# A change to a kernel

A Trainium2 kernel in raw Bass. Each change is traced through the code before it is run; then its result is given, and at the end why.

## The inputs

From the reference program:

~~~python
D_MODEL = 1024
BATCH = 1
SEQ = 1024
DEPTH = 1
CHUNK = 64
HEAD_DIM = 64
A_HEADS = 8
A_KV_HEADS = 2
A_GROUP = A_HEADS // A_KV_HEADS
A_WINDOW = 128
A_WIN_CHUNKS = A_WINDOW // CHUNK
REL_BUCKETS = 32
REL_MAX_DIST = 128
B_HEADS = 4
B_KEY_DIM = 64
B_VAL_DIM = 64
C_HEADS = 4
C_HEAD_DIM = 64
C_GROUPS = 2
C_STATE = 64
C_CONV = 4
D_HEADS = 4
D_QBLOCK = 128
N_BRANCH = 4
A_Q_W = A_HEADS * HEAD_DIM
A_KV_W = A_KV_HEADS * HEAD_DIM
B_K_W = B_HEADS * B_KEY_DIM
B_V_W = B_HEADS * B_VAL_DIM
C_INNER = C_HEADS * C_HEAD_DIM
C_BC_W = C_GROUPS * C_STATE
C_CONV_DIM = C_INNER + 2 * C_BC_W
D_W = D_HEADS * HEAD_DIM
IN_SPLITS = (A_Q_W, A_KV_W, A_KV_W, B_K_W, B_K_W, B_V_W, B_V_W, C_INNER, C_CONV_DIM, C_HEADS, D_W, D_W, D_W, D_HEADS, N_BRANCH * D_MODEL)
D_IN = sum(IN_SPLITS)
N_EXPERTS = 64
N_EXPERT_GROUPS = 8
TOPK_GROUPS = 4
TOP_K = 6
EXPERT_FF = 256
SHARED_FF = 256
ROUTED_SCALE = 2.5
MOE_BLOCK = 128
MOE_BLOCKS_PER_STEP = 8
DEEPNORM_ALPHA = (2.0 * DEPTH) ** 0.25
~~~

The reference program's inputs, by name, type and shape:

~~~text
x: float32 [1, 1024, 1024]
ln_in_g: float32 [1024]
ln_in_b: float32 [1024]
w_in: float32 [1, 1024, 7432]
a_sinks: float32 [1, 8]
rel_bias: float32 [32, 8]
b_lower_bounds: float32 [1, 256]
b_norm_w: float32 [1, 256]
c_conv_w: float32 [1, 4, 512]
c_conv_b: float32 [1, 512]
c_dt_bias: float32 [1, 4]
c_a_log: float32 [1, 4]
c_d_skip: float32 [1, 4]
c_norm_w: float32 [1, 256]
d_f_bias: float32 [1, 4]
w_br_a: float32 [1, 512, 1024]
w_br_b: float32 [1, 256, 1024]
w_br_c: float32 [1, 256, 1024]
w_br_d: float32 [1, 256, 1024]
w_out: float32 [1, 1024, 1024]
ln1_g: float32 [1, 1024]
ln1_b: float32 [1, 1024]
w_router: float32 [1, 1024, 64]
router_bias: float32 [1, 64]
w_exp_gate: float32 [1, 64, 1024, 256]
w_exp_up: float32 [1, 64, 1024, 256]
w_exp_down: float32 [1, 64, 256, 1024]
w_sh_gate: float32 [1, 1024, 256]
w_sh_up: float32 [1, 1024, 256]
w_sh_down: float32 [1, 256, 1024]
ln2_g: float32 [1, 1024]
ln2_b: float32 [1, 1024]
~~~

## The kernel

This version passes the check below. Parts that the changes do not touch are left out, as marked.

~~~python
from contextlib import ExitStack
import numpy as np
import concourse.bass as bass
from concourse import mybir
F32 = mybir.dt.float32
BF16 = mybir.dt.bfloat16
U32 = mybir.dt.uint32
I32 = mybir.dt.int32
ALU = mybir.AluOpType
ACT = mybir.ActivationFunctionType
AX = mybir.AxisListType
P = 128
D = 1024
T = 1024
KT = D // P
NT = T // P
HALF = 512
HD = 64
# ... lines 19 to 22 left out
NE, TOPK, GROUPS, TOPG = 64, 6, 8, 4
# ... lines 24 to 30 left out
SPILLED = GATES_A + GATES_B + GATES_C + GATES_D
# ... lines 32 to 39 left out
R2 = R1 + 8192
R3 = R2 + 8192
WK = R3 + 6400
ARENA = WK + 5400
# ... lines 44 to 48 left out
def bcast(ap, shape):
    return ap.to_broadcast(shape)
def setup(nc, ctx, ins):
    g = Shared()
    g.nc, g.ctx, g.ins = nc, ctx, ins
    def sb(name, shape, dt=F32):
        return ctx.enter_context(nc.sbuf_tensor(name, shape, dt))
# ... lines 56 to 58 left out
    def sem(name):
        stage_sems.append(keep(name))
        return stage_sems[-1]
# ... lines 62 to 65 left out
    g.sb, g.sem, g.keep, g.release = sb, sem, keep, release
    g.arena = sb("arena", [P, ARENA])
    def region(at, *dims):
        n = int(np.prod(dims))
        assert at + n <= ARENA
        names = "abcd"[:len(dims)]
        ap = g.arena[:, at:at + n]
        if len(dims) == 1:
            return ap
        kw = {c: d for c, d in zip(names, dims)}
        return ap.rearrange(f"p ({' '.join(names)}) -> p {' '.join(names)}", **kw)
    g.region = region
    g.bank = ctx.enter_context(nc.psum_tensor("banks", [P, 8, HALF], F32))
    g.hT = region(HT0, KT, T)
    g.yT = region(YT0, 10, T)
    g.wslot = [region(W0 + i * SLOT, KT, 256) for i in range(2)]
    g.qA = region(R1, A_PAIRS, T)
    g.kA = region(R1 + 4096, 2, HD + T)
    g.vA = region(R1 + 4096 + 2 * (HD + T), NT, P)
    g.qB = region(R2, 2, T)
    g.fB = region(R2 + 2048, 2, T)
    g.igB = region(R2 + 4096, NT, 512)
    g.cX = region(R3, 4, T + 3)
    g.zC = region(R3 + 4 * (T + 3), NT, 256)
    g.qD = region(R1, 2, T)
# ... lines 91 to 98 stand in the diff
    g.dskip = sb("dskip", [P, 4])
    g.rowbias, g.rowlog = sb("rowbias", [8, 1]), sb("rowlog", [8, 1])
    g.lbB = sb("lbB", [P, 2])
    g.normB, g.normC = sb("normB", [P, 2]), sb("normC", [P, 2])
    g.convw, g.convb = sb("convw", [P, 4, 4]), sb("convb", [P, 4])
    g.relb, g.onehot = sb("relb", [32, A_HEADS]), region(YT0 + 9 * T, 256)[0:32]
    g.index, g.list, g.flag = sb("index", [P, 4, 2], U32), sb("list", [P, 4, 3]), sb("flag", [P, 2])
    g.row_to = sb("row_to", [P, 2], U32)
    g.relwide = region(WK + 3584, A_HEADS, P)[0:32]
    g.const_ready, g.params = keep("const_ready"), keep("params")
# ... lines 109 to 111 left out
def plan_slots(g):
    w = g.ins["w_in"][0].rearrange("(k p) n -> p k n", p=P)
    S = []
    def slot(pieces, units):
        S.append(Slot(pieces=[(at, w[:, :, c:c + n]) for at, c, n in pieces], units=units))
# ... lines 117 to 128 left out
    slot([(0, CDT, 4), (4, DF, 4)], fm(lambda act, h, bank: [(g.rows[:, h * HALF:(h + 1) * HALF], bank)], 0, 8))
# ... lines 130 to 144 left out
    g.S = S
    g.slots_a = len(S)
    gate_slots(g, 0, GATES_A)
    g.slots_b = len(S)
    slot(whole(DQ), fm(plain(g.qD[:, 0, :])) + fm(plain(g.qD[:, 1, :]), P))
    slot(whole(DK), fm(halves(g.kD[:, 0], 0)) + fm(halves(g.kD[:, 1], 0), P))
    slot(whole(DV), tm(wide(g.vD, 0), 0, 256, 2))
    gate_slots(g, GATES_A, GATES_A + GATES_B)
    g.slots_c = len(S)
    gate_slots(g, GATES_A + GATES_B, GATES_A + GATES_B + GATES_C)
    g.slots_d = len(S)
    gate_slots(g, GATES_A + GATES_B + GATES_C, SPILLED)
    g.slots_merge = len(S)
    gate_slots(g, SPILLED, KT // 2 * 4)
    g.U = [(n, u) for n, s in enumerate(S) for u in s.units]
    g.first_unit = [sum(len(s.units) for s in S[:n]) for n in range(len(S) + 1)]
# ... lines 161 to 164 left out
def gate_slots(g, first, last):
    w = g.ins["w_in"][0].rearrange("(k p) n -> p k n", p=P)
    for q in range(first, last):
        jj, b = divmod(q, 4)
        c = GATE + b * D + jj * 256
        g.S.append(Slot(pieces=[(0, w[:, :, c:c + 256])],
# ... lines 171 to 174 left out
    for at, src in g.S[n].pieces:
# ... lines 176 to 184 left out
    n, (kind, col, width, at, _) = g.U[u]
# ... lines 186 to 189 left out
    w, bank = g.wslot[n % 2], proj_bank(g, u, banks)
    if kind == "fm":
        mm = pe.matmul(bank[0:width], w[:, q, col:col + width], g.hT[:, q, at * HALF:(at + 1) * HALF],
                       start=(q == 0), stop=(q == KT - 1))
# ... lines 194 to 203 left out
    n, (kind, col, width, at, place) = g.U[u]
    act.wait_ge(g.proj_ready, u + 1)
    bank = proj_bank(g, u, banks)
# ... lines 207 to 209 left out
def filler(g, pe, first_slot, last_slot):
    parts = [(u, q) for u in range(g.first_unit[first_slot], g.first_unit[last_slot]) for q in range(KT)]
    def fill(n=None):
        n = len(parts) if n is None else n
        for u, q in parts[:n]:
            project_part(g, pe, u, q, (6, 7))
        del parts[:n]
# ... lines 217 to 223 left out
def stager(g, act, first_slot, last_slot, staging):
    units = list(range(g.first_unit[first_slot], g.first_unit[last_slot]))
    done = [0]
    def stage(n=None):
        n = len(units) if n is None else min(n, len(units))
        for u in units[done[0]:n]:
            stage_gate(g, act, u, staging)
        done[0] = max(done[0], n)
    return stage
# ... lines 233 to 241 left out
def norm_in(g):
    nc, sem, bank = g.nc, g.sem, g.bank
    x = g.region(YT0, NT, D)
    stats, mv = g.sb("stats0", [P, NT, 2, 6]), g.sb("mv0", [P, NT, 2])
    rstd = g.sb("rstd0", [P, NT])
    relval = g.region(WK + A_HEADS * WIN, A_HEADS, 256)
    skew = nc.dram_tensor("skew", [P * A_HEADS * 256], F32, kind="Internal").ap()
    g.biasA = g.region(WK, A_HEADS, WIN)
    stat_done, mean_done, var_eps, std_done, rstd_done = map(sem, (
        "stat_done", "mean_done", "var_eps", "std_done", "rstd_done"))
    x_in = [sem(f"x_in{m}") for m in range(NT)]
    x_normed, xT_ready, xT_read = sem("x_normed"), sem("xT_ready"), [sem("xT_read0"), sem("xT_read1")]
    zeroed, rel_wide, rel_ready, rel_read, rel_stored, bias_in = map(sem, (
        "zeroed", "rel_wide", "rel_ready", "rel_read", "rel_stored", "bias_in"))
    xt = g.ins["x"][0].rearrange("(m p) d -> m p d", p=P)
    with nc.Block() as block:
# ... lines 258 to 283 left out
            sp.dma_start(skew.rearrange("(p n) -> p n", p=P),
                         relval.rearrange("p a b -> p (a b)")).then_inc(rel_stored, 16)
            sp.wait_ge(rel_stored, 16)
            wide = A_HEADS * 256
            view = bass.AP(tensor=skew.tensor, offset=63, ap=[[wide - 1, P], [256, A_HEADS], [1, WIN]])
            sp.dma_start(g.biasA, view).then_inc(bias_in, 16)
            sp.wait_ge(bias_in, 16)
        @block.gpsimd
        def _(pool):
# ... lines 293 to 299 stand in the diff
                               pattern=[[1, P]], channel_multiplier=-1).then_inc(g.const_ready, 1)
            pool.affine_select(out=g.neg_above[:], in_=g.neg_above[:], compare_op=ALU.is_ge, fill=NEG, base=0,
                               pattern=[[-1, P]], channel_multiplier=1).then_inc(g.const_ready, 1)
        @block.scalar
        def _(act):
            def turned(h):
                for k in range(0, KT, 2):
                    i = h * KT + k
                    act.wait_ge(xT_ready, i + 1)
# ... lines 309 to 322 left out
        def _(dve):
# ... lines 324 to 352 left out
            dve.tensor_copy(g.relwide, bcast(g.relb[:].unsqueeze(2), [32, A_HEADS, P])).then_inc(rel_wide, 1)
            turned(0)
            normalize(1)
            turned(1)
        @block.tensor
        def _(pe):
            def bias_rows():
                pe.wait_ge(rel_wide, 1)
                for h in range(A_HEADS):
                    mm = pe.matmul(bank[:, 4 + h // 2, (h % 2) * 256:(h % 2 + 1) * 256],
# ... lines 363 to 369 stand in the diff
                pe.wait_ge(x_normed, 4 * (h + 1))
                for k in range(KT):
                    i = h * KT + k
                    if i >= 4:
                        pe.wait_ge(xT_read[i % 2], (i - 4) // 2 + 1)
                    for m in range(4):
                        mm = pe.transpose(bank[:, i % 4, m * P:(m + 1) * P],
                                          x[:, 4 * h + m, k * P:(k + 1) * P], g.ident[:])
                    mm.then_inc(xT_ready, 1)
def project(g):
# ... lines 380 to 382 left out
    zero_pad = g.sem("zero_pad")
    with g.nc.Block() as block:
        @block.sync
        def _(sp):
            for n in range(2, g.slots_a + 2):
                load_slot(g, sp, n)
        @block.gpsimd
        def _(pool):
            pool.memset(g.kA[:, :, 0:HD], 0.0).then_inc(zero_pad, 1)
            pool.memset(g.cX[:, :, 0:3], 0.0).then_inc(zero_pad, 1)
            pool.wait_ge(zero_pad, 2)
            pool.memset(g.kA[HD:P, 0, HD:], 0.0).then_inc(zero_pad, 1)
            pool.wait_ge(zero_pad, 3)
            pool.memset(g.kA[0:HD, 1, HD:], 0.0).then_inc(zero_pad, 1)
        @block.tensor
        def _(pe):
            for u in range(n_units):
                project_unit(g, pe, u, banks)
        @block.scalar
        def _(act):
            for u in range(n_units):
                read_unit(g, act, u, banks)
def mix_a(g):
    nc, sem, bank = g.nc, g.sem, g.bank
    probs = [g.region(WK + 1536 + 512 * i, 2, 256) for i in range(2)]
    probsT = [g.region(WK + 2560 + 512 * i, 2, 2, P) for i in range(2)]
    y = g.region(WK + 3584, A_HEADS * HD)
    maxA, negA = g.sb("maxA", [P, NT, 2, 4]), g.sb("negA", [P, NT, 2, 4])
    sumA, sinkA = g.sb("sumA", [P, NT, 2, 4]), g.sb("sinkA", [P, NT, 2, 4])
    N = NT * 4
    staging = g.region(WK + 4864, HALF)
    (scores, rowmax, negmax, probs_done, pT_ready, pT_read, pv_done, sink_gap, sink_exp, den_done, rden,
     y_done, yT_ready, yT_read, masked) = [sem("a_" + n) for n in (
         "scores", "rowmax", "negmax", "probs", "pT_ready", "pT_read", "pv", "sink_gap", "sink_exp", "den",
# ... lines 417 to 419 left out
    def read_yT(act, m):
        act.wait_ge(yT_ready, m + 1)
        act.activation(g.yT[:, 0:4, m * P:(m + 1) * P], bank[:, 4 + m % 2, :].rearrange("p (c n) -> p c n", c=4),
                       ACT.Copy).then_inc(yT_read, 1)
    with nc.Block() as block:
        @block.sync
        def _(sp):
            spill_gates(g, sp, g.slots_a, g.slots_b, staging)
        @block.gpsimd
        def _(pool):
            for b in range(2):
                pool.memset(probs[b], 0.0).then_inc(masked, 1)
            pool.wait_ge(masked, 2)
            pool.memset(g.biasA[0:HD, :, P:WIN], 8 * NEG).then_inc(masked, 1)
            pool.wait_ge(masked, 3)
            pool.memset(g.biasA[HD:P, :, 0:HD], 8 * NEG).then_inc(masked, 1)
        @block.tensor
        def _(pe):
# ... lines 438 to 470 left out
            fill = filler(g, pe, g.slots_a, g.slots_b)
# ... lines 472 to 532 left out
        def _(act):
            stage = stager(g, act, g.slots_a, g.slots_b, staging)
# ... lines 535 to 552 left out
def mix_b(g):
    nc, sem, bank = g.nc, g.sem, g.bank
    N = 2 * NT
# ... lines 556 to 558 left out
    at = WK + 2048
# ... lines 560 to 571 left out
    zeroed = g.sem("zero_kd")
    (lb0, lb1, lb2, lb3, sig, gate, keyed, floored, logged, scanned, cleared, gap, gap_min, gap_exp, kf, qg, qg_min,
     qg_exp, qz_done, expb_done, qdec_done, klast, kdec_done, att_ready, att_read, att_cut, kT_ready, kT_read, o_ready,
     o_read, u_ready, st_done, gt, silu1, silu2, sqd, ssd, sse, ssq, ssr, n1, n2, yT_ready, yT_read) = [
        sem("b_" + n) for n in (
# ... lines 577 to 590 left out
    def cut(pool, u):
        pool.wait_ge(att_read, u + 1)
        pool.affine_select(out=att[u % 2], in_=att[u % 2], compare_op=ALU.is_ge, fill=0.0, base=0,
                           pattern=[[0, 2], [1, P]], channel_multiplier=-1).then_inc(att_cut, 1)
    with nc.Block() as block:
        @block.sync
        def _(sp):
            spill_gates(g, sp, g.slots_b, g.slots_c, staging)
        @block.gpsimd
        def _(pool):
            pool.memset(g.kD[HD:P, :, 0, :], 0.0).then_inc(zeroed, 1)
            pool.wait_ge(zeroed, 1)
            pool.memset(g.kD[0:HD, :, 1, :], 0.0).then_inc(zeroed, 1)
            pool.wait_ge(zeroed, 2)
# ... lines 605 to 610 left out
            for u in range(N):
# ... lines 612 to 616 left out
                pool.tensor_tensor(gapsb[u % 2], bcast(mids(j, m).unsqueeze(2), [P, NSUB, P]),
                                   bcast(b.unsqueeze(1), [P, NSUB, P]), ALU.subtract).then_inc(gap, 1)
# ... lines 619 to 622 left out
        def _(act):
# ... lines 624 to 663 left out
            act.wait_ge(kdec_done, N)
# ... lines 665 to 676 left out
        def _(dve):
# ... lines 678 to 701 left out
            for u in range(N):
# ... lines 703 to 707 left out
                dve.tensor_tensor(qgap, b.rearrange("p (i s) -> p i s", i=NSUB),
                                  bcast(mids(j, m).unsqueeze(2), [P, NSUB, SUB]), ALU.subtract).then_inc(qg, 1)
# ... lines 710 to 714 left out
                dve.tensor_tensor(gapsb[k], gapsb[k], bcast(kk.unsqueeze(1), [P, NSUB, P]), ALU.mult).then_inc(kf, 1)
# ... lines 716 to 736 left out
            dve.wait_ge(kf, N)
# ... lines 738 to 753 left out
            for m in range(NT):
                o = o_all[:, m, :].rearrange("p (h n) -> p h n", h=4)
                dve.tensor_tensor(o, o, bcast(ss[:, m, :].unsqueeze(2), [P, 4, HD]), ALU.mult).then_inc(n1, 1)
        @block.tensor
        def _(pe):
            fill = filler(g, pe, g.slots_b, g.slots_c)
# ... lines 760 to 772 left out
            def turn_key(u):
# ... lines 774 to 776 left out
                pe.transpose(bank[:, 2, 0:P], kdec, g.ident[:]).then_inc(kT_ready, 1)
            def outputs(u):
# ... lines 779 to 785 left out
                pe.matmul(out, qdec, state[:, j].rearrange("p h n -> p (h n)"), start=True, stop=True,
                          skip_group_check=True)
# ... lines 788 to 817 left out
def mix_c(g):
    nc, sem, bank = g.nc, g.sem, g.bank
# ... lines 820 to 823 left out
    at = WK
# ... lines 825 to 835 left out
    sel, sel2 = g.region(at + 4096, 4, P)[0:8], g.region(at + 4608, 2, P)[0:8]
# ... lines 837 to 842 left out
    s = {n: sem("c_" + n) for n in names}
# ... lines 844 to 848 left out
    with nc.Block() as block:
        @block.sync
        def _(sp):
            spill_gates(g, sp, g.slots_c, g.slots_d, staging)
        @block.gpsimd
        def _(pool):
            pool.memset(keep, 1.0).then_inc(s["keepd"], 1)
            pool.wait_ge(s["keepd"], 1)
            pool.memset(keep[0:4, 0:T:P], 0.0).then_inc(s["keepd"], 1)
            pool.memset(state, 0.0).then_inc(s["clear"], 1)
            pool.wait_ge(s["silu"], 3)
            pool.wait_ge(s["clear"], 1)
            pool.memset(cz, 0.0).then_inc(s["clear"], 1)
            for m in range(NT):
                pool.wait_ge(s["tmr"], m + 1)
                if m:
                    pool.wait_ge(s["yr"], m)
                pool.tensor_tensor(skip.rearrange("p (h n) -> p h n", h=4),
                                   tm[:, 0:256].rearrange("p (h n) -> p h n", h=4),
                                   bcast(g.dskip[:].unsqueeze(2), [P, 4, HD]), ALU.mult).then_inc(s["skip"], 1)
        @block.scalar
        def _(act):
            stage = stager(g, act, g.slots_c, g.slots_d, staging)
            act.activation(neglog[:], g.rowlog[:], ACT.Exp).then_inc(s["nl"], 1)
            act.wait_ge(s["z1"], 1)
            act.activation(ab, g.rows[:], ACT.Abs).then_inc(s["z2"], 1)
# ... lines 875 to 913 left out
            for m in range(NT):
                act.wait_ge(s["yT"], m + 1)
# ... lines 916 to 918 left out
                ins.then_inc(s["yTr"], 1)
            stage()
        @block.vector
        def _(dve):
# ... lines 923 to 926 left out
            dve.tensor_scalar(g.rows[:], g.rows[:], g.rowbias[:], neg_row, ALU.add, ALU.mult).then_inc(s["z1"], 1)
# ... lines 928 to 939 left out
            dve.tensor_copy(sel, bcast(g.ident[0:8, 0:4].unsqueeze(2), [8, 4, P])).then_inc(s["sel"], 1)
            dve.tensor_copy(sel2[:, :, 0:HD], bcast(g.ident[0:8, 0:2].unsqueeze(2), [8, 2, HD])).then_inc(s["sel"], 1)
            dve.tensor_copy(sel2[:, :, HD:P], bcast(g.ident[0:8, 2:4].unsqueeze(2), [8, 2, HD])).then_inc(s["sel"], 1)
# ... lines 943 to 961 left out
            for m in range(NT):
# ... lines 963 to 966 left out
                dve.tensor_tensor(xdt.rearrange("p (h n) -> p h n", h=4),
                                  tm[:, 0:256].rearrange("p (h n) -> p h n", h=4),
                                  bcast(cols[:, m, 0, 0:4].unsqueeze(2), [P, 4, HD]), ALU.mult).then_inc(s["xdt"], 1)
                dve.wait_ge(s["E"], 4 * (m + 1))
                dve.wait_ge(s["CB"], m + 1)
                dve.tensor_tensor(att.rearrange("p (a r) n -> p a r n", a=2),
                                  E.rearrange("p (a r) n -> p a r n", a=2),
                                  bcast(bank[:, 3, 0:256].rearrange("p (a n) -> p a n", a=2).unsqueeze(2),
                                        [P, 2, 2, P]), ALU.mult).then_inc(s["att"], 1)
                dve.wait_ge(s["eb"], m + 1)
                dve.tensor_tensor(cdec, eb, bcast(tile(xc[:, 3, :], m).unsqueeze(1), [P, 2, P]),
# ... lines 978 to 981 left out
                dve.tensor_tensor(xdec.rearrange("p (h n) -> p h n", h=4), xdt.rearrange("p (h n) -> p h n", h=4),
                                  bcast(E[:, :, P - 1:P], [P, 4, HD]), ALU.mult).then_inc(s["xdec"], 1)
# ... lines 984 to 1010 left out
            for m in range(NT):
                o = o_all[:, m, :].rearrange("p (h n) -> p h n", h=2)
                dve.tensor_tensor(o, o, bcast(ss[:, m, :].unsqueeze(2), [P, 2, P]), ALU.mult).then_inc(s["n1"], 1)
        @block.tensor
        def _(pe):
            fill = filler(g, pe, g.slots_c, g.slots_d)
            fill(22)
            pe.wait_ge(s["summed"], 1)
            for m in range(NT):
                pe.transpose(bank[:, 5, 16 * m:16 * m + 8], tile(sp_rows, m), g.ident[0:8, 0:8])
                mm = pe.transpose(bank[:, 5, 16 * m + 8:16 * m + 16], tile(dec_rows, m), g.ident[0:8, 0:8])
            mm.then_inc(s["colsT"], 1)
            fill(14)
            pe.wait_ge(s["sel"], 3)
            pe.wait_ge(s["colsr"], 2)
            pe.wait_ge(s["silu"], 4)
            pe.wait_ge(s["cpad"], 2)
            for m in range(NT):
                if m:
                    pe.wait_ge(s["tmr"], m)
                for i in range(3):
                    mm = pe.transpose(bank[:, 0, i * P:(i + 1) * P], tile(xc[:, i, :], m), g.ident[:])
# ... lines 1033 to 1039 stand in the diff
                                   start=False, stop=True, skip_group_check=True)
                mm.then_inc(s["rowsb"], 1)
                if m:
                    pe.wait_ge(s["eb"], m)
                for r in range(2):
                    mm = pe.matmul(bank[:, 2, r * P:(r + 1) * P], sel2[:, r, :], tile(dec_rows, m),
                                   start=True, stop=True)
                mm.then_inc(s["eb0"], 1)
                fill(2)
# ... lines 1049 to 1052 left out
                fill(3)
# ... lines 1054 to 1060 left out
                for r in range(2):
                    pe.matmul(y[:, r::2, :], cdec[:, r, :], state[:, r::2, :],
                              start=(r == 0), stop=True, skip_group_check=True)
                pe.wait_ge(s["att"], m + 1)
                pe.wait_ge(s["xdt"], m + 1)
                for h in range(4):
                    mm = pe.matmul(y[:, h, :], att[:, h, :], xdt[:, h * HD:(h + 1) * HD],
                                   start=False, stop=True, skip_group_check=True)
                mm.then_inc(s["y"], 1)
                fill(3)
                pe.wait_ge(s["xdec"], m + 1)
                pe.matmul(bank[:, 5, 0:256], tm[:, 256:384], xdec, start=True, stop=True).then_inc(s["u"], 1)
            fill(16)
            for m in range(NT):
                pe.wait_ge(s["n1"], m + 1)
                if m >= 2:
                    pe.wait_ge(s["yTr"], m - 1)
                for j in range(2):
                    mm = pe.transpose(bank[:, m % 2, j * P:(j + 1) * P], o_all[:, m, j * P:(j + 1) * P], g.ident[:])
                mm.then_inc(s["yT"], 1)
            fill()
def mix_d(g):
    nc, sem, bank = g.nc, g.sem, g.bank
    N = 4 * NT
# ... lines 1085 to 1095 stand in the diff
    staging = g.region(WK + 4864, HALF)
# ... lines 1097 to 1107 stand in the diff
                    pe.wait_ge(s["P"], u - 1)
                    pe.wait_ge(s["mx"], u - 1)
# ... lines 1110 to 1121 stand in the diff
                pe.wait_ge(s["P"], u + 1)
                if h == 2 and i:
                    pe.wait_ge(s["yTr"], i)
                for c, tiles in enumerate(groups(i)):
                    if c:
                        fill(2)
                    n = first_turn[u] + c
                    if n:
                        pe.wait_ge(s["pTr"], n)
                    for kt in tiles:
                        mm = pe.transpose(bank[:, 4, (kt % 4) * P:(kt % 4 + 1) * P],
                                          probs[u % 2][:, kt * P:(kt + 1) * P], g.ident[:])
                    mm.then_inc(s["pT"], 1)
            def values(u):
                i, h = divmod(u, 4)
                pe.wait_ge(s["pTr"], first_turn[u + 1])
# ... lines 1138 to 1142 left out
                mm.then_inc(s["pv"], 1)
            def turn_y(i):
                pe.wait_ge(s["y"], i + 1)
                pe.wait_ge(s["pTr"], first_turn[min(4 * i + 6, N)])
                for c in range(2):
                    mm = pe.transpose(bank[:, 4, c * P:(c + 1) * P], y[:, c * P:(c + 1) * P], g.ident[:])
                mm.then_inc(s["yT"], 1)
            for i in range(N + 2):
                if i < N:
                    score(i)
# ... lines 1153 to 1159 stand in the diff
                        turn_y((i - 2) // 4 - 1)
            turn_y(NT - 1)
# ... lines 1162 to 1169 stand in the diff
                flat = bank[:, 2 * (u % 2):2 * (u % 2) + 2, :].rearrange("p b n -> p (b n)")
                dve.tensor_reduce(mx[:, i, h:h + 1], flat[:, 0:(i + 1) * P], AX.X, ALU.max).then_inc(s["mx"], 1)
                dve.wait_ge(s["mx"], u + 1)
                dve.tensor_scalar(neg[:, i, h:h + 1], mx[:, i, h:h + 1], -0.125, None, ALU.mult).then_inc(s["neg"], 1)
            def turned(u):
                i, h = divmod(u, 4)
                if u >= 2:
                    dve.wait_ge(s["pv"], u - 1)
                for c, tiles in enumerate(groups(i)):
                    dve.wait_ge(s["pT"], first_turn[u] + c + 1)
                    dve.tensor_copy(probsT[u % 2][:, tiles.start:tiles.stop, :].rearrange("p a n -> p (a n)"),
                                    bank[:, 4, 0:len(tiles) * P]).then_inc(s["pTr"], 1)
            def norm(i):
                dve.wait_ge(s["P"], 4 * i + 4)
                dve.reciprocal(den[:, i], den[:, i]).then_inc(s["rd"], 1)
                dve.wait_ge(s["rd"], i + 1)
                dve.wait_ge(s["pv"], 4 * i + 4)
                if i:
                    dve.wait_ge(s["yT"], i)
                dve.tensor_tensor(y.rearrange("p (h n) -> p h n", h=4),
                                  bank[:, 5, 0:256].rearrange("p (h n) -> p h n", h=4),
                                  bcast(den[:, i].unsqueeze(2), [P, 4, HD]), ALU.mult).then_inc(s["y"], 1)
            for i in range(N + 2):
                if i < N:
                    maxes(i)
                if 1 <= i < N + 1:
# ... lines 1196 to 1199 left out
        def _(act):
            def read_yT(i):
                act.wait_ge(s["yT"], i + 1)
                act.activation(g.yT[:, 8:10, i * P:(i + 1) * P],
                               bank[:, 4, 0:256].rearrange("p (c n) -> p c n", c=2), ACT.Copy).then_inc(s["yTr"], 1)
            stage = stager(g, act, g.slots_d, g.slots_merge, staging)
            for u in range(N):
                i, h = divmod(u, 4)
                act.wait_ge(s["neg"], u + 1)
                if u >= 2:
                    act.wait_ge(s["pT"], first_turn[u - 1])
# ... lines 1211 to 1217 stand in the diff
            stage()
WBR = R1
MERGED = WBR + 10 * D
WOUT = MERGED + KT * T
def merge(g):
    nc, sem, bank = g.nc, g.sem, g.bank
    banks = (6, 7)
    N, S = len(g.gate_unit), 4 * SPILLED
    order = sorted(range(N), key=lambda v: (v + 0.5) / S if v < S else (v - S) / (N - S))
# ... lines 1227 to 1230 left out
    s = {n: sem("m_" + n) for n in "wbr br sig prod sum".split()}
    gate_in = [sem(f"gate_in{i}") for i in range(3)]
# ... lines 1233 to 1239 left out
    with nc.Block() as block:
        @block.sync
        def _(sp):
            for a, w in zip(tiles, (g.ins["w_br_a"], g.ins["w_br_b"], g.ins["w_br_c"], g.ins["w_br_d"])):
                sp.dma_start(wbr[:, a.start:a.stop, :], w[0].rearrange("(k p) n -> p k n", p=P)).then_inc(s["wbr"], 16)
            for p, v in enumerate(order):
                if p == 3:
                    sp.dma_start(g.region(WOUT, KT, D),
                                 g.ins["w_out"][0].rearrange("(k p) n -> p k n", p=P)).then_inc(wout_in, 16)
                if v < S:
                    if p >= 3:
                        sp.wait_ge(s["sum"], p - 2)
                    sp.dma_start(sig[p % 3], g.gates[v]).then_inc(gate_in[p % 3], 16)
                elif v % 4 == 3:
                    n = g.U[g.gate_unit[v]][0]
                    if n + 2 < len(g.S):
                        load_slot(g, sp, n + 2)
        @block.tensor
        def _(pe):
            ahead = [v for v in order if v >= S][:2]
            for v in ahead:
                project_unit(g, pe, g.gate_unit[v], banks)
            for p, v in enumerate(order):
                j, b, h = place(v)
                if v >= S and v not in ahead:
                    project_unit(g, pe, g.gate_unit[v], banks)
                if p == 0:
                    pe.wait_ge(s["wbr"], 64)
                if p >= 2:
                    pe.wait_ge(s["prod"], p - 1)
                for k in tiles[b]:
                    mm = pe.matmul(bank[:, 4 + p % 2, :], wbr[:, k, j * P:(j + 1) * P],
                                   g.yT[:, k, h * HALF:(h + 1) * HALF],
                                   start=(k == tiles[b][0]), stop=(k == tiles[b][-1]))
                mm.then_inc(s["br"], 1)
        @block.scalar
        def _(act):
            for p, v in enumerate(order):
                if v < S:
                    back[p % 3] += 1
                    act.wait_ge(gate_in[p % 3], 16 * back[p % 3])
                    act.activation(sig[p % 3], sig[p % 3], ACT.Sigmoid).then_inc(s["sig"], 1)
                else:
                    u = g.gate_unit[v]
                    act.wait_ge(g.proj_ready, u + 1)
                    if p >= 3:
                        act.wait_ge(s["sum"], p - 2)
                    act.activation(sig[p % 3], proj_bank(g, u, banks), ACT.Sigmoid).then_inc(g.proj_read, 1)
        @block.vector
        def _(dve):
            read = 0
            for p, v in enumerate(order):
                if v < S:
                    read += 1
                    dve.wait_ge(s["sig"], read)
                else:
                    dve.wait_ge(g.proj_read, g.gate_unit[v] + 1)
                dve.wait_ge(s["br"], p + 1)
                dve.tensor_tensor(sig[p % 3], sig[p % 3], bank[:, 4 + p % 2, :], ALU.mult).then_inc(s["prod"], 1)
        @block.gpsimd
        def _(pool):
            for p, v in enumerate(order):
                j, b, h = place(v)
                pool.wait_ge(s["prod"], p + 1)
                dst = merged[:, j, h * HALF:(h + 1) * HALF]
                if b == 0:
                    pool.tensor_copy(dst, sig[p % 3]).then_inc(s["sum"], 1)
                else:
                    pool.wait_ge(s["sum"], p)
                    pool.tensor_tensor(dst, dst, sig[p % 3], ALU.add).then_inc(s["sum"], 1)
BASE = YT0
SHARED = R1
LISTS = 47104
def out_norm(g):
    nc, sem, bank = g.nc, g.sem, g.bank
# ... lines 1315 to 1322 left out
    base = g.region(BASE, NT, D)
    g.base = base
    at = WOUT + KT * D
# ... lines 1326 to 1331 left out
    sel, rbias, iota64 = take(NE), take(NE), take(NE)
# ... lines 1333 to 1340 left out
    s = {n: sem("o_" + n) for n in (
        "w scaled mix st ag ve sd rs xn b T0 Tr lg lgr gu si hid hT hTr dn base iota chain").split()}
    flat2 = lambda a: bank[:, a:a + 2, :].rearrange("p b n -> p (b n)")
    with nc.Block() as block:
        @block.sync
        def _(sp):
            def row(a):
                return a.rearrange("(a n) -> a n", a=1).to_broadcast([P, D])
            loads = [(wgu[:, :, 0:FF], g.ins["w_sh_gate"][0].rearrange("(k p) n -> p k n", p=P)),
                     (wgu[:, :, FF:], g.ins["w_sh_up"][0].rearrange("(k p) n -> p k n", p=P)),
                     (wdn, g.ins["w_sh_down"][0].rearrange("(k p) n -> p k n", p=P)),
                     (wr, g.ins["w_router"][0].rearrange("(k p) n -> p k n", p=P)),
                     (g1, row(g.ins["ln1_g"][0])), (b1, row(g.ins["ln1_b"][0]))]
            for dst, src in loads:
                sp.dma_start(dst, src).then_inc(s["w"], 16)
            sp.dma_start(rbias, g.ins["router_bias"][0].rearrange("(a n) -> a n", a=1).to_broadcast([P, NE])
                         ).then_inc(s["w"], 16)
            for m in range(NT):
                sp.wait_ge(s["b"], m + 1)
                sp.dma_start(g.h1_rows[m * P:(m + 1) * P, :], h1[m % 2]).then_inc(g.h1_stored[m % 2], 16)
        @block.tensor
        def _(pe):
# ... lines 1363 to 1406 left out
            def down(m):
                pe.wait_ge(s["hTr"], m + 1)
                if m:
                    pe.wait_ge(s["base"], m)
# ... lines 1411 to 1428 left out
        def _(dve):
            dve.tensor_scalar(scaled, g.ident[:], ALPHA, None, ALU.mult).then_inc(s["scaled"], 1)
            dve.wait_ge(s["w"], 112)
            def norm(m):
# ... lines 1433 to 1442 left out
                if m >= 2:
                    sum_base(m - 2)
                    dve.wait_ge(s["T0"], m - 1)
                    dve.wait_ge(s["base"], m - 1)
# ... lines 1447 to 1452 left out
            def sum_base(m):
                dve.wait_ge(s["dn"], m + 1)
                dve.scalar_tensor_tensor(out=base[:, m, :], in0=h1[m % 2], scalar=ALPHA, in1=flat2(6),
                                         op0=ALU.mult, op1=ALU.add).then_inc(s["base"], 1)
# ... lines 1457 to 1501 left out
        def _(pool):
            pool.iota(iota64, pattern=[[1, NE]], base=0, channel_multiplier=0,
                      allow_small_or_imprecise_dtypes=True).then_inc(s["iota"], 1)
            pool.iota(iota8, pattern=[[1, GROUPS]], base=0, channel_multiplier=0,
                      allow_small_or_imprecise_dtypes=True).then_inc(s["iota"], 1)
# ... lines 1507 to 1533 left out
def route(g):
    nc, sem, bank = g.nc, g.sem, g.bank
    at = 0
# ... lines 1537 to 1548 left out
    before, ones = take(P), take(P)
# ... lines 1550 to 1557 left out
    s = {n: sem("r_" + n) for n in "k0 k1 sc ch cnt fin".split()}
    step = [0]
    g.exp_in = [g.keep(f"exp_in{i}") for i in range(4)]
    with nc.Block() as block:
        @block.sync
        def _(sp):
            for e in range(3):
                load_expert(g, sp, e)
        @block.gpsimd
        def _(pool):
# ... lines 1568 to 1573 left out
            pool.memset(ones, 1.0).then_inc(s["k0"], 1)
# ... lines 1575 to 1578 left out
            pool.affine_select(out=before, in_=before, compare_op=ALU.is_gt, fill=0.0, base=0,
                               pattern=[[1, P]], channel_multiplier=-1).then_inc(s["k1"], 1)
# ... lines 1581 to 1585 left out
        def _(act):
            act.activation(chosen, g.chosen, ACT.Copy).then_inc(s["ch"], 1)
            act.activation(scores, g.scores, ACT.Copy).then_inc(s["sc"], 1)
        @block.tensor
        def _(pe):
            pe.wait_ge(s["k1"], 1)
            pe.wait_ge(s["ch"], 1)
            for m in range(NT):
                mm = pe.matmul(bank[:, 0, m * NE:(m + 1) * NE], before, chosen[:, m, :],
                               start=True, stop=(m == 0))
                for a in range(m):
                    mm = pe.matmul(bank[:, 0, m * NE:(m + 1) * NE], ones, chosen[:, a, :],
                                   start=False, stop=(a == m - 1))
            for m in range(NT):
                mm = pe.matmul(bank[:, 1, 0:NE], ones, chosen[:, m, :], start=(m == 0), stop=(m == NT - 1))
            mm.then_inc(s["cnt"], 1)
# ... lines 1602 to 1639 left out
def overflow_tables(g, dve, part, then):
    ovhot = g.region(R1, 48, NE)
    over, ovend, ones, iota48 = g.over, g.ovend, g.ones64, g.iota48
# ... lines 1643 to 1661 left out
def load_expert(g, sp, e, slot=None, sems=None):
# ... lines 1663 to 1669 left out
def experts(g):
    nc, sem, bank = g.nc, g.sem, g.bank
# ... lines 1672 to 1674 left out
    s = {n: sem("e_" + n) for n in names}
    gathered, stored = [sem(f"gathered{k}") for k in range(4)], [sem("stored0"), sem("stored1")]
# ... lines 1677 to 1699 left out
        def _(sp):
            def load(i, c):
                sp.wait_ge(s["down"], val(i, c) + 1)
                load_expert(g, sp, val(i, c) + 4, c)
            sp.wait_ge(gathered[2], 16)
            load_expert(g, sp, 3)
            with sp.Fori(0, NE // 4 - 1) as i:
                for c in range(4):
                    load(i, c)
# ... lines 1709 to 1870 left out
    at = [0]
# ... lines 1872 to 1916 left out
        mm = pe.transpose(g.bank[:, k // 4, (k % 4) * P:(k % 4 + 1) * P], cols[:, k, :], g.ident[:])
    return mm
def up_products(g, pe, xT, slot):
    wgu, _ = expert_weights(g, slot)
    for k in range(KT):
        mm = pe.matmul(g.bank[:, 2, :], xT[:, k, :], wgu[:, k, :], start=(k == 0), stop=(k == KT - 1))
# ... lines 1923 to 1926 left out
        mm = pe.transpose(g.bank[:, 3, k * P:(k + 1) * P], cols[:, k, :], g.ident[:])
    return mm
def down_products(g, pe, hidT, slot):
    _, wdn = expert_weights(g, slot)
# ... lines 1931 to 1935 left out
def overflow(g):
    nc, sem, bank = g.nc, g.sem, g.bank
    w = expert_work(g)
    names = "places q lst list flag idx turned xTa xTb up silu hid hT hTr down ya yb to gathered stored free".split()
    s = {n: sem("v_" + n) for n in names}
    places = g.region(LISTS, P)
    loaded = [sem("v_loaded")]
# ... lines 1943 to 1949 left out
        def _(sp):
            def body(o, e):
                sp.wait_ge(s["down"], o + 1)
                load_expert(g, sp, e, 0, loaded)
            blocks(sp, body)
# ... lines 1955 to 1998 left out
        def _(act):
            def body(o, e):
                act.wait_ge(s["turned"], o + 1)
                act.activation(w.xT[:, 0:4, :].rearrange("p k n -> p (k n)"), bank[:, 0, :],
                               ACT.Copy).then_inc(s["xTa"], 1)
                act.wait_ge(s["up"], o + 1)
                act.activation(w.silu, bank[:, 2, 0:FF], ACT.Silu).then_inc(s["silu"], 1)
                act.wait_ge(s["hT"], o + 1)
                act.activation(w.hidT.rearrange("p k n -> p (k n)"), bank[:, 3, 0:FF], ACT.Copy).then_inc(s["hTr"], 1)
                act.wait_ge(s["down"], o + 2)
                act.activation(w.y[0][:, 0:HALF], bank[:, 4, :], ACT.Copy, scale=w.list[:, 0, 2:3]).then_inc(s["ya"], 1)
            blocks(act, body, False)
        @block.gpsimd
        def _(pool):
            w.bounds = g.bounds
            def body(o, e):
                pool.wait_ge(s["idx"], o + 1)
                gather_rows(g, pool, w, 0, 0).then_inc(s["gathered"], 16)
                pool.wait_ge(s["ya"], o + 1)
                pool.wait_ge(s["yb"], o + 1)
                pool.wait_ge(s["to"], o + 1)
                scatter_rows(g, pool, w, 0).then_inc(s["stored"], 16)
                pool.wait_ge(s["stored"], (o + 1) * 16)
                pool.sem_inc(s["free"], 1)
            pool.sem_inc(s["free"], 1)
            blocks(pool, body, False)
def finish(g):
    nc, sem, bank = g.nc, g.sem, g.bank
    rows = [g.region(YT0 + 8192 + TOPK * D * i, TOPK, D) for i in range(3)]
    g2, b2 = g.region(0, D), g.region(D, D)
    res = [g.region(2 * D + D * i, D) for i in range(2)]
    base = g.base
    stats, mv, rstd = g.stats, g.mv, g.rstd
    names = "gb four five a d st ag ve sd rs xn g2 b2".split()
    s = {n: sem("f_" + n) for n in names}
    four_in = [sem(f"four_in{i}") for i in range(3)]
    two_in = [sem(f"two_in{i}") for i in range(3)]
    out_done = [sem("out_done0"), sem("out_done1")]
# ... lines 2037 to 2040 left out
    with nc.Block() as block:
        @block.sync
        def _(sp):
            for dst, src in ((g2, g.ins["ln2_g"][0]), (b2, g.ins["ln2_b"][0])):
                sp.dma_start(dst, src.rearrange("(a n) -> a n", a=1).to_broadcast([P, D])).then_inc(s["gb"], 16)
            for m in range(NT):
                if m >= 3:
                    sp.wait_ge(s["d"], m - 2)
                    sp.wait_ge(s["four"], m - 2)
                sp.dma_start(rows[m % 3][:, 0:4, :], y[m][:, 0:4, :]).then_inc(four_in[m % 3], 16)
                sp.dma_start(rows[m % 3][:, 4:, :], y[m][:, 4:, :]).then_inc(two_in[m % 3], 16)
        @block.tensor
        def _(pe):
            for m in range(NT):
                pe.wait_ge(four_in[m % 3], 16 * (m // 3 + 1))
                if m >= 2:
                    pe.wait_ge(s["a"], m - 1)
                for h in range(2):
                    for k in range(4):
                        mm = pe.matmul(bank[:, 2 * (m % 2) + h, :], g.ident[:],
                                       rows[m % 3][:, k, h * HALF:(h + 1) * HALF], start=(k == 0), stop=(k == 3))
                mm.then_inc(s["four"], 1)
        @block.gpsimd
        def _(pool):
            def two_sum(m):
                r = rows[m % 3]
                pool.wait_ge(two_in[m % 3], 16 * (m // 3 + 1))
                pool.tensor_tensor(r[:, 4, :], r[:, 4, :], r[:, 5, :], ALU.add).then_inc(s["five"], 1)
            for m in range(NT):
                two_sum(m)
# ... lines 2071 to 2099 left out
        def _(act):
            for m in range(NT):
                act.wait_ge(s["ve"], m + 1)
                act.activation(rstd[:], rstd[:], ACT.Sqrt).then_inc(s["sd"], 1)
                if m:
                    store(act, m - 1)
            store(act, NT - 1)
            for k in range(2):
                act.wait_ge(out_done[k], 16 * NT // 2)
# ... lines 2109 to 2156 left out
~~~

## The check

Each version is built for the chip and then run in the instruction-level simulator with its race detector on. The run must end, and the outputs must be finite and agree with the reference within bounds. A version can fail by a data race, a semaphore race, a deadlock, NaN or inf, wrong values, a read of memory that it has not written, or a refusal by the build. The simulator fills memory that was never written with NaN and refuses most reads of bytes that still belong to an earlier tile.

## Change 1, to the kernel above

~~~diff
--- before.py
+++ after.py
@@ -91,8 +91,9 @@
     g.kD = region(R1 + 2048, 2, 2, T)
     g.vD = region(R1 + 2048 + 4096, NT, 256)
     g.ident = sb("ident", [P, P])
-    g.neg_below = sb("neg_below", [P, P])
-    g.neg_above = sb("neg_above", [P, P])
+    g.ident16 = sb("ident16", [P, P], BF16)
+    g.neg_below = sb("neg_below", [P, P], BF16)
+    g.neg_above = sb("neg_above", [P, P], BF16)
     g.g_in, g.b_in = sb("g_in", [P, KT]), sb("b_in", [P, KT])
     g.rows = sb("rows", [8, T])
     g.sinks = sb("sinks", [P, A_HEADS])
@@ -293,7 +294,10 @@
             pool.memset(g.ident[:], 0.0).then_inc(zeroed, 1)
             pool.memset(g.neg_below[:], 0.0).then_inc(zeroed, 1)
             pool.memset(g.neg_above[:], 0.0).then_inc(zeroed, 1)
-            pool.wait_ge(zeroed, 3)
+            pool.memset(g.ident16[:], 0.0).then_inc(zeroed, 1)
+            pool.wait_ge(zeroed, 4)
+            pool.affine_select(out=g.ident16[:], in_=g.ident16[:], compare_op=ALU.not_equal, fill=1.0, base=0,
+                               pattern=[[-1, P]], channel_multiplier=1).then_inc(g.const_ready, 1)
             pool.affine_select(out=g.ident[:], in_=g.ident[:], compare_op=ALU.not_equal, fill=1.0, base=0,
                                pattern=[[-1, P]], channel_multiplier=1).then_inc(g.const_ready, 1)
             pool.affine_select(out=g.neg_below[:], in_=g.neg_below[:], compare_op=ALU.is_ge, fill=NEG, base=0,
@@ -363,7 +367,7 @@
                                    g.relwide[:, h, :], g.onehot, start=True, stop=True)
                     if h % 2:
                         mm.then_inc(rel_ready, 1)
-            pe.wait_ge(g.const_ready, 3)
+            pe.wait_ge(g.const_ready, 4)
             for h in range(2):
                 if h:
                     bias_rows()
@@ -1033,7 +1037,7 @@
                 mm.then_inc(s["tmT"], 1)
                 if m:
                     pe.wait_ge(s["E"], 4 * m)
-                pe.matmul(bank[:, 1, :], g.ident[:], bcast(g.neg_below[:].unsqueeze(1), [P, 4, P]),
+                pe.matmul(bank[:, 1, :], g.ident16[:], bcast(g.neg_below[:].unsqueeze(1), [P, 4, P]),
                           start=True, stop=True, skip_group_check=True)
                 for h in range(4):
                     mm = pe.matmul(bank[:, 1, h * P:(h + 1) * P], sel[:, h, :], tile(dec_rows, m),
@@ -1085,11 +1089,12 @@
     probs = [g.region(WK + 1024 * i, T) for i in range(2)]
     probsT = [g.region(WK + 2048 + 1024 * i, NT, P) for i in range(2)]
     y = g.region(WK + 4096, 256)
-    sel = g.region(WK + 4352, 4, P)[0:8]
+    drop, qO = g.region(R2, T)[0:8], g.region(R2 + T, 2, T)
     mx, neg = g.sb("maxD", [P, NT, 4]), g.sb("negD", [P, NT, 4])
     den = g.sb("denD", [P, NT, 4])
     s = {n: sem("d_" + n) for n in
-                           "sel S mx neg P pT pTr pv rd y yT yTr".split()}
+                           "drop odd ones S mx neg P pT pTr pv rd y yT yTr".split()}
+    drop_in = sem("d_drop_in")
     def groups(i):
         return [range(a, min(a + 4, i + 1)) for a in range(0, i + 1, 4)]
     first_turn = [sum(len(groups(v // 4)) for v in range(u)) for u in range(N + 1)]
@@ -1097,11 +1102,24 @@
     with nc.Block() as block:
         @block.sync
         def _(sp):
+            sp.wait_ge(s["drop"], 1)
+            for h in range(4):
+                at = HD if h % 2 == 0 else 0
+                sp.dma_start(g.kD[at:at + 1, h // 2, h % 2, :], drop[4 + h:5 + h, :]).then_inc(drop_in, 16)
             spill_gates(g, sp, g.slots_d, g.slots_merge, staging)
+        @block.gpsimd
+        def _(pool):
+            pool.tensor_copy(qO[HD:P], g.qD[HD:P]).then_inc(s["odd"], 1)
+            pool.memset(qO[0:HD], 0.0).then_inc(s["odd"], 1)
+            pool.wait_ge(s["odd"], 2)
+            pool.memset(qO[0:1], 1.0).then_inc(s["ones"], 1)
+            pool.memset(g.qD[HD:HD + 1], 1.0).then_inc(s["ones"], 1)
         @block.tensor
         def _(pe):
             fill = filler(g, pe, g.slots_d, g.slots_merge)
-            pe.wait_ge(s["sel"], 1)
+            fill(10)
+            pe.wait_ge(s["ones"], 2)
+            pe.wait_ge(drop_in, 64)
             def score(u):
                 i, h = divmod(u, 4)
                 if u >= 2:
@@ -1110,12 +1128,11 @@
                 for c in range(0, (i + 1) * P, HALF):
                     n = min(HALF, (i + 1) * P - c)
                     out = bank[:, 2 * (u % 2) + c // HALF, 0:n]
-                    pe.matmul(out, g.qD[:, h // 2, i * P:(i + 1) * P], g.kD[:, h // 2, h % 2, c:c + n],
+                    q = (g.qD, qO)[h % 2]
+                    pe.matmul(out, q[:, h // 2, i * P:(i + 1) * P], g.kD[:, h // 2, h % 2, c:c + n],
                               start=True, stop=True, skip_group_check=True)
-                    mm = pe.matmul(out, sel[:, h, :], g.rows[:, c:c + n],
-                                   start=False, stop=True, skip_group_check=True)
                 out = bank[:, 2 * (u % 2) + i // 4, (i % 4) * P:(i % 4 + 1) * P]
-                pe.matmul(out, g.ident[:], g.neg_above[:], start=False, stop=True,
+                pe.matmul(out, g.ident16[:], g.neg_above[:], start=False, stop=True,
                           skip_group_check=True).then_inc(s["S"], 1)
             def turn(u):
                 i, h = divmod(u, 4)
@@ -1153,7 +1170,7 @@
                 fill(2 if i < N // 2 else 1)
                 if 1 <= i < N + 1:
                     turn(i - 1)
-                fill(3 if i < N // 2 else 0)
+                fill(2 if i < N // 2 else 1)
                 if i >= 2:
                     values(i - 2)
                     if i > 2 and (i - 2) % 4 == 0:
@@ -1162,8 +1179,7 @@
             fill()
         @block.vector
         def _(dve):
-            dve.tensor_scalar(sel, bcast(g.ident[0:8, 4:8].unsqueeze(2), [8, 4, P]), -8.0, None,
-                              ALU.mult).then_inc(s["sel"], 1)
+            dve.tensor_scalar(drop, g.rows[:], -8.0, None, ALU.mult).then_inc(s["drop"], 1)
             def maxes(u):
                 i, h = divmod(u, 4)
                 dve.wait_ge(s["S"], u + 1)
@@ -1211,7 +1227,7 @@
                 flat = bank[:, 2 * (u % 2):2 * (u % 2) + 2, :].rearrange("p b n -> p (b n)")
                 act.activation(probs[u % 2][:, 0:(i + 1) * P], flat[:, 0:(i + 1) * P], ACT.Exp, scale=0.125,
                                bias=neg[:, i, h:h + 1], accum_out=den[:, i, h:h + 1]).then_inc(s["P"], 1)
-                stage((3 * u + 2 * min(u, N // 2)) // KT)
+                stage((10 + 4 * u) // KT)
                 if u >= 6 and (u - 6) % 4 == 0:
                     read_yT((u - 6) // 4)
             read_yT(NT - 1)
~~~

### Trace

1. Hunks in order.
 - setup: adds `g.ident16` (BF16, [P, P]); `g.neg_below` and `g.neg_above` become BF16.
 - norm_in, gpsimd: one more memset on `zeroed`, wait 4; one more affine_select on `const_ready`.
 - norm_in, tensor: `const_ready` wait goes 3 to 4.
 - mix_c: the mask matmul into bank 1 uses `ident16`.
 - mix_d head: `sel` goes; `drop` at R2, `qO` at R2+T; semaphores `drop`, `odd`, `ones`, `drop_in`.
 - mix_d sync and gpsimd: four row DMAs into `g.kD`; pool builds `qO` and writes ones into `g.qD`.
 - mix_d tensor: `fill(10)`, two waits, the `sel` matmul removed, `qO` for odd heads, bf16 mask, other fill counts.
 - mix_d vector: `drop` replaces `sel`. Scalar: `stage((10 + 4 * u) // KT)`.

2. Constants. Four memsets each add 1 to `zeroed`, and `pool.wait_ge(zeroed, 4)` covers them all. The four affine_selects give `const_ready` = 4, all incremented by Pool, and the PE needs 4, so ident, ident16 and both masks are complete. The printed Pool block has no other increment of `const_ready`. Other waiters in norm_in's omitted lines cannot be checked. Space: ident16 adds 256 bytes per partition and the two masks save 512, so the total falls.

3. Is a bf16 mask legal and accurate? Both operands of each mask matmul are bf16 and the output is an F32 bank. The neighbouring fp32 matmuls are separate instructions adding in PSUM, which the Trainium skill's PSUM page describes as FP32 accumulation. Ident16 holds exact 0 and 1. NEG is in an omitted line; bf16 keeps the fp32 exponent range, so a large negative fill stays large and finite. In mix_c the mask matmul has `start=True` over the whole bank, and the `sel` matmuls add with `start=False`, as before.

4. Space for `drop` and `qO`. `drop` spans R2..R2+1024 and `qO` spans R2+1024..R2+3072. `g.vD` starts at R1+6144 and takes 8*256 = 2048, ending at R1+8192 = R2, so it is untouched. R2 held `qB` and part of `fB`, inputs of branch B, whose block has ended. Mix_d's `probs`, `probsT`, `y` and `staging` all start at WK or above. Merge's WBR and MERGED reuse the area only in a later block. No live overlap is printed.

5. Is the algebra unchanged? Old: `sel[:, h, :]` was -8 at row 4+h, giving -8*rows[4+h, c] for every query. New: `drop` is -8*rows, and row 4+h goes to `kD`. For h = 0: destination partition 64, `kD[64, 0, 0, :]`. mix_b zeroed `kD[HD:P, :, 0, :]`, so that plane is key in 0..63, drop in 64, zero in 65..127. The moving side's partner is `qD[:, 0]` with partition 64 set to 1. The sum is q·k + drop. Partitions 65..127 of qD hold the odd head's query but meet zeros.
 For h = 3: destination partition 0, `kD[0, 1, 1, :]`; `kD[0:HD, :, 1, :]` was zeroed and keys are in 64..127. `qO` has 1 in partition 0, zero in 1..63, and the odd query in 64..127. The sum is again right. The odd query in partition 64 must be copied before the overwrite, which the next step tests.

6. Pool order. `qO[HD:P]` copies `qD[HD:P]`, and `qO[0:HD]` is zeroed; each adds 1 to `odd`. `pool.wait_ge(s["odd"], 2)` comes before `memset(qO[0:1], 1.0)` and `memset(g.qD[HD:HD + 1], 1.0)`. Could the ones overtake the copy? No: the semaphore wait holds both ones writes until the copy and the zeros, which raise `odd` to 2, are complete. Starts are partitions 0 and 64, and all operands are SBUF. PE waits `ones` 2, hence both ones writes, and through Pool's own wait the copy and the zeros.

7. DMA. SP waits `drop` 1, which DVE's first instruction gives without any wait. Source `drop[4 + h:5 + h, :]` and destination `kD[at:at + 1, h // 2, h % 2, :]` are both [1, T] F32. Four transfers give 64, and PE waits for all 64, so partial counts mislead nobody. The destinations are four distinct rows. Readers of kD in mix_d are only `score`, after the wait. `drop_in` becomes `d_drop_in`, distinct from `d_drop`.

8. Does removing the `sel` matmul break the group? For i = 5 the chunks are c = 0 (n = 512) and c = 512 (n = 256), in two banks, each `start=True`. The mask goes to bank offset i//4 = 1, columns 128..255, already written by the second chunk, so its bits are set and it adds. `S` rides the last matmul. The deleted `mm` was not used later in `score`. The removed `sel` wait has no other user in mix_d's printed lines.

9. Can stage and fill deadlock? `fill(10)` gives 10 parts: unit 0 whole, two of unit 1. Their banks were freed by mix_c's final `stage()`. Iterations i < 16 fill 2+2 = 4. Iteration 16 fills 1+1 = 2, since turn(15) has i = 3 and one group. From 17 on, 1+1 plus the `fill(2)` in a two-group turn = 4. Parts at the end of iteration u are 14+4u for u < 16 and 12+4u for u >= 16 until the parts run out.
 ACT after P(u) wants (10+4u)//8 units. The tightest case is u = 4i+2 with i >= 1: turn(u) waits `yTr` i, which `read_yT` gives only after that stage. PE reaches one further fill before turn(u). For u = 6: 38+2 = 40 parts against 34 wanted. For u = 14: 70+1 against 66. For u = 26: 116+1 against 114. Enough each time.

10. The opposite direction: can PE fill wait on a stage that waits on PE? Bank reuse would make unit v need unit v-2 read (the wait itself is omitted). In iteration i < 16 parts run from 10+4i to 13+4i, needing at most (13+4i)//8 - 1 units read. score(i) is done and turn(i-2) was issued, so ACT can pass stage(i-1), whose (6+4i)//8 units are filled, and P(i), then stage(i). For i = 6: unit 4 needs 3 reads; stage(5) gives 30//8 = 3. For i = 17: parts 76..79, unit 9 needs 8 reads; stage(16) gives 74//8 = 9. `read_yT(0)` at u = 6 comes after stage(6), and turn_y(0) at the end of iteration 6 needs nothing beyond it. If the parts run out, `min(n, len(units))` and the final `fill()` and `stage()` close the count.

11. SP's new wait precedes `spill_gates`. ACT staging may wait on a spill, but `drop` depends on nothing in this block, so no cycle arises.

12. Weighing. No printed line shows a fault. The riskiest new access is the ones write into `qD[64]`, which destroys an odd query row that `qO` needs; `pool.wait_ge(s["odd"], 2)` closes it, and PE's `ones` and `drop_in` waits close the reads. What remains unseen is any stale use of the masks or of `const_ready` in omitted lines. The forecast is a pass.

Verdict before the run: it passes the check (chance of passing: 88 in 100).

### Result

The version passed the check. It also gave the right result on a Trainium2 chip.

## Why change 1 passed

A near version deadlocked:

~~~text
DeadlockException: Deadlock detected!
simulate(): machine quiescent with 14 timeline(s) still parked — deadlock:
  Core 0: PE waits for ACT, ACT waits for PE.
  The program has branches, so an instruction said to be still to come may never run.
  Core 0: PE is stuck at I-5034 (Matmult, kernel.py:193): proj_read (Sem103) is 96 and must be >= 97. ACT I-5761 (Activation, kernel.py:224) would add 1, but comes 4 instructions after I-5755, where ACT is stuck; 21 more instructions would add to it.
[cut]
~~~

From that version to this one:

~~~diff
--- before.py
+++ after.py
@@ -1228,5 +1228,5 @@
                 act.activation(probs[u % 2][:, 0:(i + 1) * P], flat[:, 0:(i + 1) * P], ACT.Exp, scale=0.125,
                                bias=neg[:, i, h:h + 1], accum_out=den[:, i, h:h + 1]).then_inc(s["P"], 1)
-                stage((10 + 2 * u + 2 * min(u, N // 2)) // KT)
+                stage((10 + 4 * u) // KT)
                 if u >= 6 and (u - 6) % 4 == 0:
                     read_yT((u - 6) // 4)
~~~

The fragile place is the balance between PE's `fill` and ACT's `stage` in `mix_d`. PE projects gate units into two banks, and the message shows that its projection waits on `proj_read`, which ACT's staging raises. PE has issued 12+4u parts by the end of iteration u for u from 16 to 29, four per iteration from 17 to 29. `stage((10 + 4 * u) // KT)` follows at the same rate. At iteration 22 PE starts part 96, local unit 12, which needs 11 reads if a unit waits for the one two before it; `stage(21)` already gives 94//8 = 11.

The near version's `10 + 2 * u + 2 * min(u, N // 2)` is identical up to u = 16, then grows by only 2. `stage(22)` gives 86//8 = 10 units, one short, matching "is 96 and must be >= 97". ACT is then likely parked in `read_yT(4)`, which waits for `turn_y(4)` at the end of iteration 22, behind PE's blocked fill; the message does not name that wait. The eleventh unit comes only with `stage(23)`, 88//8.

The rule comes from the code and the message: staging must neither fall behind the fills nor ask for units not yet projected. The passing line meets both; at u = 26, 117 parts stand against 114.

The trace in hindsight. The forecast was right. Steps 9 and 10 decided it, by setting parts issued against units staged in both directions.

Step 9 has a false number: "For u = 14: 70+1 against 66". Iteration 15 is below N // 2, so its first fill is 2, giving 72; the margin holds.

Step 10 tested the late half only at i = 17, where the near formula also passes (76//8 = 9 after u = 17), so the trip where that formula fails, i = 22, was not run by hand. The passing formula holds there. Step 10 rested on the left-out projection wait; the message confirms a wait on `proj_read`, not its exact expression.

The run settles the doubt about mask and `const_ready` uses in left-out lines for this version.

To carry over. When a change alters how many projection parts PE interleaves per iteration, recount the ACT staging formula against the fills in both directions through the late iterations, including where the fill rate changes.
